# A change to a kernel

A Trainium2 kernel in raw Bass. Each change is traced through the code before it is run; then its result is given, and at the end why.

## The inputs

From the reference program:

~~~python
D_MODEL = 1024
BATCH = 1
SEQ = 512
DEPTH = 2
N_META = 16
MIX_WIDTH = D_MODEL
DIFF_WIDTH = MIX_WIDTH // 2
FOX_WIDTH = MIX_WIDTH - DIFF_WIDTH
DIFF_QK_DIM = 64
DIFF_V_DIM = 2 * DIFF_QK_DIM
DIFF_HEADS = DIFF_WIDTH // DIFF_V_DIM
FOX_HEAD_DIM = 64
FOX_HEADS = FOX_WIDTH // FOX_HEAD_DIM
ROPE_THETA = 10000.0
Q_BLOCK = 128
NORM_EPS = 1e-6
SPLITS = (DIFF_HEADS * 2 * DIFF_QK_DIM, DIFF_HEADS * 2 * DIFF_QK_DIM, DIFF_WIDTH, DIFF_WIDTH,
          FOX_WIDTH, FOX_WIDTH, FOX_WIDTH, FOX_WIDTH, FOX_HEADS)
PROJ_WIDTH = sum(SPLITS)
GRID_W = 64
CTX_LEN = 256
N_MIXERS = 4
ROPE_BASE = 10000.0
NEG_INF = -1e30
NA_HEADS = 16
NA_HEAD_DIM = D_MODEL // NA_HEADS
NA_WIN_ROWS = 8
NA_WIN_COLS = 16
RW_HEAD = 64
RW_HEADS = D_MODEL // RW_HEAD
RW_DECAY_LORA = 64
RW_ICLR_LORA = 64
RW_GATE_LORA = 128
RW_GN_EPS = 64e-5
MLA_HEADS = 16
MLA_Q_RANK = 384
MLA_KV_RANK = 256
MLA_NOPE = 64
MLA_ROPE = 32
MLA_V = 64
SWA_Q_HEADS = 16
SWA_KV_HEADS = 4
SWA_HEAD_DIM = 64
def setup_inputs(seed=0):
    out = dict(first_inputs(seed))
    for name, value in second_inputs(seed + 1).items():
        if name != "x":
            out[name + "_2"] = value
    return out
def setup_inputs(seed=0):
    import zlib
    import numpy as np
    out = dict(_drawn_inputs(seed))
    spreads = {}
    factors = {'subln_g': 5.066,
     'na_q_g_2': 8.0,
     'na_k_g_2': 8.0,
     'na_rpb_2': 5.027,
     'rw_w1_2': 6.646,
     'rw_w2_2': 6.873,
     'rw_ln_g_2': 3.751,
     'rw_ln_b_2': 21.844}
    for name, (base, spread) in spreads.items():
        noise = np.random.default_rng([zlib.crc32(name.encode()), seed]).standard_normal(out[name].shape)
        drawn = base * np.exp(spread * noise) if base else spread * noise
        out[name] = jnp.asarray(drawn.astype(out[name].dtype))
    for name, factor in factors.items():
        out[name] = (out[name] * factor).astype(out[name].dtype)
    return out
~~~

## The kernel

This version passes the check below. Parts that the changes do not touch are left out, as marked.

~~~python
from contextlib import ExitStack, contextmanager
import math
import numpy as np
import concourse.bass as bass
import concourse.mybir as mybir
F32 = mybir.dt.float32
ALU = mybir.AluOpType
ACT = mybir.ActivationFunctionType
AX = mybir.AxisListType
P = 128
BANK = 512
BANKS = 8
D = 1024
KD = D // P
SEQ = 512
LT = SEQ // P
# ... lines 17 to 19 left out
DEPTH = 2
EPS = 1e-6
HEAD = 64
CHUNK = 512
SLOTS = 3
# ... lines 25 to 30 left out
def bank(k, b, n=BANK, first=0):
    return k.psum[:, b * BANK + first:b * BANK + first + n]
@contextmanager
def stage(k, names):
    k.stage_no += 1
    sems = {n: k.nc.alloc_semaphore(f"{n}_{k.stage_no}") for n in names.split()}
    with k.nc.Block() as block:
        yield block, Named(sems)
    k.nc.clear_and_free_semaphores(list(sems.values()))
    k.nc.all_engine_barrier()
class Chain:
    def __init__(self, eng, sem, base=0):
        self.eng, self.sem, self.base, self.n = eng, sem, base, 0
    def __call__(self, ins):
        self.n += 1
        ins.then_inc(self.sem, 1)
        self.eng.wait_ge(self.sem, self.base + self.n)
def load_chunk(k, sp, c):
    slot = c % SLOTS
    for place, src in k.chunks[c]:
        sp.dma_start(place(k.ring[:, slot]), src).then_inc(k.chunk_loaded[slot], 16)
def feed(k, sp, c0, product, ends):
    for n, end in enumerate(ends):
        if c0 + n + SLOTS < len(k.chunks):
            sp.wait_ge(product, end)
            load_chunk(k, sp, c0 + n + SLOTS)
def chunk_here(k, pe, c):
    total = 16 * sum(len(k.chunks[x]) for x in range(c % SLOTS, c + 1, SLOTS))
    pe.wait_ge(k.chunk_loaded[c % SLOTS], total)
    return k.ring[:, c % SLOTS]
def columns(w, n):
    src = w[:, n * CHUNK:(n + 1) * CHUNK].rearrange("(a p) n -> p a n", p=P)
    return [(lambda slot: slot, src)]
def turn_count(segs):
    return len(segs) * KD
def turn_tensor(k, pe, s, src, segs, strided=False):
    j = 0
    block = lambda rows, t, a: src[0:rows, t, a * P:(a + 1) * P]
    if strided:
        block = lambda rows, t, a: src[0:rows, t, :].rearrange("r (f a) -> r a f", a=KD)[:, a, :]
    for tiles, rows, _ in segs:
# ... lines 72 to 81 left out
def turn_out(k, eng, s, dst, segs, scale, shift, mine, grid=False):
    j = 0
    for g, (tiles, rows, col) in enumerate(segs):
# ... lines 85 to 99 left out
def turn(k, src, dst, segs, scale=None, shift=None):
    with stage(k, "turned act_turned dve_turned") as (block, s):
        @block.tensor
        def _(pe):
            turn_tensor(k, pe, s, src, segs)
        @block.scalar
        def _(act):
            turn_out(k, act, s, dst, segs, scale, shift, 0)
        @block.vector
        def _(dve):
            turn_out(k, dve, s, dst, segs, scale, shift, 1)
def norm_turn(k, src, xn, dst, segs, scale, shift=None, strided=False, grid=False):
    nc = k.nc
    tiles = [(t, rows) for ts, rows, _ in segs for t in ts]
    with ExitStack() as mem, stage(k, "cleared summed rooted inverted normed turned act_turned dve_turned") as (block, s):
        junk = mem.enter_context(nc.sbuf_tensor(f"junk{k.stage_no}", [P, D], F32))
        stat = mem.enter_context(nc.sbuf_tensor(f"stat{k.stage_no}", [P, 3, 8], F32))
        @block.gpsimd
        def _(pool):
            nc.gpsimd.memset(stat[:, 0, :], 1.0).then_inc(s.cleared, 1)
# ... lines 120 to 131 left out
        def _(dve):
            dve.wait_ge(s.rooted, 1)
            nc.vector.reciprocal(stat[:, 2, :], stat[:, 1, :]).then_inc(s.inverted, 1)
            dve.wait_ge(s.inverted, 1)
            for n, (t, rows) in enumerate(tiles):
                nc.vector.tensor_scalar(xn[0:rows, t, :], src[0:rows, t, :], stat[0:rows, 2, n:n + 1], None,
                                        ALU.mult).then_inc(s.normed, 1)
            turn_out(k, dve, s, dst, segs, scale, shift, 1, grid)
        @block.tensor
        def _(pe):
            pe.wait_ge(s.normed, len(tiles))
            turn_tensor(k, pe, s, xn, segs, strided)
TOK = SEQ + NMETA
HSEGS = [(list(range(LT)), P, 0), ([LT], NMETA, SEQ)]
# ... lines 146 to 193 stand in the diff
                        last = nc.tensor.matmul(bank(k, b), uT[:, a, t * P:(t + 1) * P], w[:, a, :], **st)
                    else:
                        for q in range(META_PARTS):
# ... lines 197 to 235 stand in the diff
    lam_init = 0.8 - 0.6 * math.exp(-0.3 * l)
    with ExitStack() as mem, stage(k, "mirrored rotated act_step dve_step summed gated lam_exp") as (block, s):
        room = spare[:, :, :].rearrange("p a b -> p (a b)")
# ... lines 239 to 242 left out
        def _(sp):
            sp.wait_ge(s.summed, 2)
            sp.dma_start(k.decay_rows[l], ncum[:, :]).then_inc(k.decay_stored, 16)
            sp.wait_ge(k.decay_stored, 16 * (l + 1))
            sp.dma_start(nb, k.decay_rows[l].partition_broadcast(P)).then_inc(k.decay_here, 16)
        @block.tensor
        def _(pe):
            for j in range(8):
                if j >= 4:
                    pe.wait_ge(s.rotated, j - 3)
                nc.tensor.matmul(bank(k, 2 * (j % 4)), k.rope_mirror[:, :], qkT[:, j, 0:SEQ], start=True, stop=True)
                nc.tensor.matmul(bank(k, 2 * (j % 4) + 1, NMETA), k.rope_mirror[:, :], qkT[:, j, SEQ:TOK],
                                 start=True, stop=True).then_inc(s.mirrored, 1)
        @block.scalar
        def _(act):
            act.wait_ge(s.dve_step, 2)
            nc.scalar.activation(lam[:, 2:4], lam[:, 0:2], ACT.Exp).then_inc(s.lam_exp, 1)
            chain = Chain(act, s.act_step)
            chain(nc.scalar.activation(work[:, 0, :], zf[:, :], ACT.Abs))
            chain(nc.scalar.activation(work[:, 1, :], work[:, 0, :], ACT.Exp, scale=-1.0))
            chain(nc.scalar.activation(work[:, 0, :], work[:, 1, :], ACT.Ln, bias=1.0))
            for t, rows in HTILES:
                nc.scalar.activation(Z[0:rows, t, :], Z[0:rows, t, :], ACT.Silu).then_inc(s.gated, 1)
# ... lines 266 to 292 left out
    pairs = []
# ... lines 294 to 300 left out
    pairs = hybrid_pairs()
# ... lines 302 to 309 left out
        sb = lambda n, shape: mem.enter_context(nc.sbuf_tensor(f"{n}{k.stage_no}", shape, F32))
# ... lines 311 to 336 left out
            def _(sp):
                copy_bias(k, sp)
# ... lines 339 to 568 left out
        sb = lambda n, shape: mem.enter_context(nc.sbuf_tensor(f"{n}{k.stage_no}", shape, F32))
# ... lines 570 to 572 left out
        def _(pool):
            nc.gpsimd.memset(stat[:, 0, :], 1.0).then_inc(s.cleared, 1)
# ... lines 575 to 593 left out
        def _(act):
            act.wait_ge(s.summed, len(tiles))
            nc.scalar.activation(stat[:, 1, :], stat[:, 0, :], ACT.Sqrt, bias=EPS, scale=1.0 / P).then_inc(s.rooted, 1)
def add_projection(k, srcT, tiles, X, gate=None, held=()):
    nc = k.nc
    c0 = k.c
    jobs = [(n, t, rows) for n in range(2) for t, rows in tiles]
# ... lines 601 to 604 left out
        def _(sp):
            for c in held:
                if c < len(k.chunks):
                    load_chunk(k, sp, c)
            feed(k, sp, c0, s.product, [len(tiles) * (n + 1) for n in range(2)])
# ... lines 610 to 632 left out
def hybrid_layer(k, l):
    nc = k.nc
    last = l == DEPTH - 1
    with ExitStack() as mem:
        sb = lambda n, shape: mem.enter_context(nc.sbuf_tensor(f"h{l}_{n}", shape, F32))
        uT = sb("uT", [P, KD, TOK])
        O = sb("O", [P, 5, D])
        norm_turn(k, k.X, O, uT, HSEGS, lambda g, a: k.norm_cols[:, l, a:a + 1])
        with ExitStack() as inner:
            sbi = lambda n, shape: inner.enter_context(nc.sbuf_tensor(f"h{l}_{n}", shape, F32))
            qkT = sbi("qkT", [P, 16, TOK])
            V = sbi("V", [P, 5, D])
            Z = sbi("Z", [P, 5, D])
# ... lines 646 to 652 stand in the diff
            hybrid_attend(k, l, qkT, V, Z, O, lam, nb, free, not last)
            tiles = HTILES[:LT] if last else HTILES
# ... lines 655 to 658 left out
        add_projection(k, uT, tiles, k.X, held=[k.c + 2])
def second_start(k, tiles, norm):
    nc = k.nc
    with ExitStack() as mem, stage(k, "here scaled summed rooted step gain_here") as (block, s):
        sb = lambda n, shape: mem.enter_context(nc.sbuf_tensor(f"{n}{k.stage_no}", shape, F32))
        junk, stat, gain = sb("junk", [P, D]), sb("stat", [P, 3, LT]), sb("gain", [P, D])
        @block.sync
        def _(sp):
# ... lines 667 to 672 stand in the diff
        @block.scalar
        def _(act):
            if not norm:
                return
            for t in range(LT):
                if t:
                    act.wait_ge(s.summed, t)
                nc.scalar.activation(junk[:, :], k.X[:, t, :], ACT.Square,
                                     accum_out=stat[:, 0, t:t + 1]).then_inc(s.summed, 1)
            act.wait_ge(s.summed, LT)
            nc.scalar.activation(stat[:, 1, :], stat[:, 0, :], ACT.Sqrt, bias=EPS, scale=1.0 / D).then_inc(s.rooted, 1)
        @block.vector
        def _(dve):
# ... lines 686 to 693 left out
            dve.wait_ge(s.here, 16 * (len(tiles) + CT))
            nc.vector.tensor_scalar(k.na_q_cols[:, :], k.na_q_cols[:, :], HEAD ** -0.5, None, ALU.mult).then_inc(s.scaled, 1)
# ... lines 696 to 770 stand in the diff
REL_ROWS, REL_COLS = 2 * WIN_ROWS - 1, 2 * WIN_COLS - 1
GRID_ROWS = SEQ // GRID
# ... lines 773 to 775 left out
TABLE = GRID * REL_ROWS
SHIFTS = (WIN_COLS - 1) * REL_ROWS + GRID_ROWS - 1
COPY = TABLE + SHIFTS + 8
# ... lines 779 to 782 left out
NA_PAIRS = NA_HEADS // 2
def copy_bias(k, sp):
    for h in range(NA_HEADS):
        src = bass.AP(tensor=k.d["na_table"].tensor, offset=h * TABLE, ap=[[0, WIN_COLS], [0, GRID_ROWS], [1, TABLE]])
        dst = bass.AP(tensor=k.bias_rows.tensor, offset=h * P * COPY,
                      ap=[[GRID_ROWS * COPY + REL_ROWS, WIN_COLS], [COPY + 1, GRID_ROWS], [1, TABLE]])
# ... lines 789 to 797 left out
        at = v * (WIN_COLS // 2)
        last = k.nc.gpsimd.tensor_tensor(bias(h)[:, v, :].rearrange("p (x r) -> p x r", r=GRID_ROWS), table[:, at:at + STRIP, 0:GRID_ROWS],
                                         k.na_mask[:, v, :].unsqueeze(2).to_broadcast([P, STRIP, GRID_ROWS]), ALU.add)
# ... lines 801 to 803 left out
    c0 = k.c
    n_tiles = LT + CT
    heads = CHUNK // HEAD
    jobs = [(n, t) for n in range(6) for t in range(n_tiles)]
    N, NV = len(jobs), 2 * n_tiles
    FIRST_BANKS = 4
    half = KD // 2
# ... lines 811 to 819 left out
        sb = lambda n, shape: mem.enter_context(nc.sbuf_tensor(f"{n}{k.stage_no}", shape, F32))
# ... lines 821 to 839 left out
        def _(pool):
            pool.wait_ge(s.product, n_tiles * 5)
            nc.gpsimd.memset(zeros, 0.0).then_inc(s.cleared, 1)
            for h in range(2):
                shade_bias(k, pool, h, raw, bias)
# ... lines 845 to 927 left out
def neighbour_attend(k, qT, kT, V, V_between, oT, room, prob, probT):
    nc = k.nc
    tiles = LT + CT
    units = [(p, t) for p in range(NA_PAIRS) for t in range(tiles)]
    N = len(units)
    raw, bias, zeros = room
    with ExitStack() as mem, stage(k, "scored peaked exped inverted normed flipped copied valued stored") as (block, s):
# ... lines 935 to 953 left out
        def _(sp):
            for h in range(2, NA_HEADS):
                load_bias(k, sp, h, raw)
        @block.gpsimd
        def _(pool):
            for h in range(2, NA_HEADS):
                if h >= 4:
                    pool.wait_ge(s.peaked, last_latent(h // 2 - 2))
                shade_bias(k, pool, h, raw, bias)
# ... lines 963 to 1049 left out
        def _(act):
# ... lines 1051 to 1056 left out
            def copy(x):
                if x >= 2:
                    act.wait_ge(s.valued, x - 1)
                for m in range(2):
                    act.wait_ge(s.flipped, 2 * x + m + 1)
                    nc.scalar.activation(probT[:, x % 2, m, 0:extent(x)], bank(k, 4 + m, extent(x)), ACT.Copy).then_inc(s.copied, 1)
            for x in range(N + 2):
                if x < N:
# ... lines 1065 to 1079 stand in the diff
        slot = lambda n: k.ring[:, (k.c + n) % SLOTS].rearrange("p a b -> p (a b)")
        shades, probs = slot(7), slot(8)
# ... lines 1082 to 1089 left out
        room = (raw, bias, zeros)
# ... lines 1091 to 1093 left out
        wide = lambda at: probs[:, at:at + pair].rearrange("p (m e) -> p m e", m=2)
# ... lines 1095 to 1098 left out
EXPERTS = 16
CAP_L, CAP_C = 2 * SEQ // EXPERTS, 2 * CTX // EXPERTS
ROUND = 4
HALF_K = KD // 2
# ... lines 1103 to 1106 left out
    rows = "(p a) n -> p a n" if j < 4 else "(a p) n -> p a n"
# ... lines 1108 to 1116 left out
        sb = lambda n, shape: mem.enter_context(nc.sbuf_tensor(f"{n}{k.stage_no}", shape, F32))
        stat = sb("stat", [P, 2, 8])
        affT, left, rank = sb("affT", [EXPERTS, TOK2]), sb("left", [EXPERTS, TOK2]), sb("rank", [EXPERTS, TOK2])
        ones = sb("ones", [EXPERTS, SEQ])
# ... lines 1121 to 1123 left out
        def _(sp):
            for t, _ in tiles:
                sp.dma_start(k.rows[t * P:(t + 1) * P, :], xn[:, t, :]).then_inc(k.rows_stored, 16)
            for t, _ in tiles:
                sp.dma_start(sums[t * P:(t + 1) * P, :], k.X[:, t, :]).then_inc(k.sums_stored, 16)
# ... lines 1129 to 1145 left out
        def _(act):
            act.wait_ge(s.step, 4)
            nc.scalar.activation(raw[:, :, :], raw[:, :, :], ACT.Exp).then_inc(s.exped, 1)
# ... lines 1149 to 1181 left out
def experts(k, l, aff, slot, sums, room_a, room_b, with_ctx):
    nc = k.nc
    c0 = k.c
# ... lines 1185 to 1195 left out
    wide = lambda r: slice(r.at * streams[0].width, r.at * streams[0].width + r.width)
# ... lines 1197 to 1203 left out
    onehot, at = carve(flat_a, 0, 2, nt, P)
    pair, at = carve(flat_a, at, 2, nt, 2)
    gate, at = carve(flat_a, at, ROUND, 4)
    xinT, at = carve(flat_a, at, 2, KD, M)
    hidT, at = carve(flat_a, at, KD, M)
    assert at <= (LT + CT) * D
    xg, at = carve(flat_b, 0, 2, D)
    y, at = carve(flat_b, at, 2, D)
    hid, at = carve(flat_b, at, W)
    silu, at = carve(flat_b, at, W)
    labels, at = carve(flat_b, at, 2 * P + LT + CT)
# ... lines 1215 to 1218 left out
    with ExitStack() as mem, stage(k, "labels_here labelled onehot placed listed begun even_here odd_here xin_flipped xin_ready up silued hid_ready flipped "
                                      "hid_copied down y_ready scattered weighted reloaded") as (block, s):
        index = mem.enter_context(nc.sbuf_tensor(f"index{k.stage_no}", [P, ROUND], mybir.dt.int32))
# ... lines 1222 to 1351 left out
        def _(dve):
# ... lines 1353 to 1360 left out
            def list_tokens(x):
                for r in streams:
                    rows = slice(r.first, r.first + r.n)
                    nc.vector.tensor_copy(index[rows, x:x + 1], bank(k, 7, 1, INDEX_AT + 2 * r.at)[rows, :])
                nc.vector.tensor_copy(gate[:, x, 0:2 * NS], bank(k, 7, 2 * NS, INDEX_AT)).then_inc(s.listed, 1)
# ... lines 1366 to 1372 stand in the diff
                        last = nc.vector.tensor_tensor(rows(h, r), got, col(GAIN, h, r), ALU.mult)
                last.then_inc(s.weighted, 1)
                dve.wait_ge(s.weighted, part + 1)
# ... lines 1376 to 1380 left out
            for b in range(2):
                nc.vector.tensor_copy(pair[:, b, :, 0:1], token_id.unsqueeze(2)).then_inc(s.labelled, 1)
# ... lines 1383 to 1390 left out
            with dve.Fori(0, EXPERTS // ROUND) as it:
                for x in range(ROUND):
# ... lines 1393 to 1405 left out
                    for r in streams:
                        for q in range(r.parts):
                            mine, cols = slice(q * r.n, (q + 1) * r.n), slice(q * r.width, (q + 1) * r.width)
# ... lines 1409 to 1413 left out
def expert_layer(k, l, with_ctx):
    nc = k.nc
    A, B, C, E = k.big
    feat = lambda buf: buf[:, :, :].rearrange("p a b -> p (a b)").rearrange("p (a b) -> p a b", a=KD)
# ... lines 1418 to 1424 stand in the diff
        route(k, l, feat(B), A, sums, aff, slot, tiles)
        experts(k, l, aff, slot, sums, C, E, with_ctx)
CH = 64
PAIRS = 8
# ... lines 1429 to 1444 left out
    halves = lambda name: [columns(d[name][0], n) for n in range(2)]
    return [lora1] + halves("rw_w_r_2") + halves("rw_w_v_2") + halves("rw_w_k_2") + [lora2, [], []] + halves("rw_w_o_2")
def rwkv_project(k, hT, xx, bufs, tw, ta, tg, R, V, K):
    nc = k.nc
    c0 = k.c
# ... lines 1450 to 1452 left out
    jobs = [(0, 0, 0, t) for t in tokens] + [(1, 0, 2 * CH, t) for t in tokens] + [(2, 0, 4 * CH, tokens[0])]
# ... lines 1454 to 1456 left out
    end = [max(j for j, x in enumerate(jobs) if x[0] == m) + 1 for m in range(6)]
    chunk_end = [max(j for j, x in enumerate(jobs) if x[1] == c) + 1 for c in range(7)]
# ... lines 1459 to 1465 stand in the diff
                h, x = hT[:, :, first:first + n], xx[:, :, first:first + n]
# ... lines 1467 to 1488 left out
        def _(act):
            out(k, act, s, jobs, range(len(jobs)), 0, tw, ta, tg, R, V, K)
# ... lines 1491 to 1509 left out
        m, c, at, moving = jobs[j]
# ... lines 1511 to 1513 left out
        done = (s.act_out, s.dve_out)[mine]
        got = bank(k, j % BANKS)
# ... lines 1516 to 1527 left out
        dst = {0: tw, 1: ta, 2: tg}.get(m)
        dst = dst[:, first:first + n] if dst is not None else (R if m == 3 else K)[:, f, first:first + n]
# ... lines 1530 to 1542 left out
        def _(sp):
            sp.dma_start(head_spread, k.d["head_spread"]).then_inc(s.table_here, 16)
            sp.dma_start(k.x_saved, k.X[:, 0:LT, :]).then_inc(s.saved, 16)
            sp.wait_ge(s.saved, 16)
# ... lines 1547 to 1619 left out
    pairs = lambda t, z: own(t, z).rearrange("p (a x) -> p a x", a=PAIRS)
# ... lines 1621 to 1707 left out
                def after(who, z, it, name):
                    wait(ev[who][z].sem, ev[who][z].value(it, name))
# ... lines 1710 to 1830 left out
                def after(who, z, it, name):
                    act.wait_ge(ev[who][z].sem, ev[who][z].value(it, name))
# ... lines 1833 to 1900 left out
                def after(who, z, it, name):
                    dve.wait_ge(ev[who][z].sem, ev[who][z].value(it, name))
# ... lines 1903 to 2045 left out
        def _(pool):
            nc.gpsimd.tensor_tensor(v3, v3, over(bonus[:, :, :].rearrange("p c a -> p (c a)")), ALU.mult).then_inc(s.bonused, 1)
# ... lines 2048 to 2099 left out
        def _(sp):
            for c in range(k.c, k.c + 3):
                if c + SLOTS < len(k.chunks):
                    load_chunk(k, sp, c + SLOTS)
    k.c += 3
def rwkv_layer(k):
    nc = k.nc
# ... lines 2107 to 2113 stand in the diff
        twc, tac = sb("twc", [P, CH]), sb("tac", [P, CH])
        d_end = sb("d_end", [P, DIRS * PAIRS])
# ... lines 2116 to 2118 left out
        V = flat(C).rearrange("p (c a i) -> p c a i", c=TOK2 // CH, a=PAIRS)
        rwkv_project(k, feat(A), feat(E), (feat(B), feat(C)), tw, ta, tg, R, V, feat(E))
        K, KK = feat(E), feat(A)
# ... lines 2122 to 2125 left out
        room = [left[:, 0:D], left[:, D:2 * D], k.gates[:, 1, :], k.gates[:, 3, :]]
# ... lines 2127 to 2130 left out
        room = flat(A)
# ... lines 2132 to 2137 left out
def weight_chunks(d, layers):
    chunks = []
    for l in range(DEPTH):
        if f"hybrid{l}" in layers:
# ... lines 2142 to 2151 stand in the diff
            chunks += rwkv_chunks(d)
        if f"moe{l}" in layers:
            chunks += [[(half_rows, expert_chunk(d, l, e, j))] for e in range(EXPERTS) for j in range(W_CHUNKS)]
    return chunks
# ... lines 2156 to 2164 stand in the diff
    "a0_cols": [P, DIRS * PAIRS], "running": [P, DIRS, 2 * CH], "before_m": [P, DIRS, CH],
    "upto_m": [P, DIRS, CH], "eye2": [P, CH], "head_ones": [P, P],
# ... lines 2167 to 2172 left out
def resident(k, mem, shapes):
    tiles = {n: mem.enter_context(k.nc.sbuf_tensor(f"{n}_sb", s, F32)) for n, s in shapes.items()}
    k.update(tiles)
    return tiles
def load_resident(k, sp, tiles, here):
    total = 0
    for name, t in tiles.items():
        src = k.d[name]
        if name == "lam_vec":
            src = src.partition_broadcast(P)
        sp.dma_start(t[:], src).then_inc(here, 16)
        total += 16
    return total
def build(nc, d, out, layers):
    k = Named(nc=nc, d=d, stage_no=0, c=0)
    k.chunks = weight_chunks(d, layers)
# ... lines 2189 to 2194 stand in the diff
    k.sums = nc.dram_tensor("sums", [TOK2, D], F32).ap()
    k.out = out[0]
    k.rows_stored, k.sums_stored, k.n_stored = nc.alloc_semaphore("rows_stored"), nc.alloc_semaphore("sums_stored"), 0
    k.x_saved = nc.dram_tensor("x_saved", [P, LT, D], F32).ap()
    with ExitStack() as mem:
        k.psum = mem.enter_context(nc.psum_tensor("psum", [P, BANKS * BANK], F32))
        k.ring = mem.enter_context(nc.sbuf_tensor("ring", [P, SLOTS, KD, CHUNK], F32))
# ... lines 2202 to 2210 stand in the diff
                    for t in range(LT):
                        sp.dma_start(k.X[:, t, :], d["x"][0, t * P:(t + 1) * P, :]).then_inc(s.here, 16)
                    sp.dma_start(k.X[0:NMETA, LT, :], d["meta_tokens"]).then_inc(s.here, 16)
# ... lines 2214 to 2219 stand in the diff
                    for l in range(DEPTH):
                        init = 0.8 - 0.6 * math.exp(-0.3 * l)
                        nc.vector.tensor_scalar(k.subln_cols[:, l, :], k.subln_cols[:, l, :], 1.0 - init, None,
                                                ALU.mult).then_inc(s.scaled, 1)
# ... lines 2224 to 2226 left out
        with ExitStack() as second:
            sb = lambda n, shape: second.enter_context(nc.sbuf_tensor(n, shape, F32))
# ... lines 2229 to 2240 stand in the diff
                    rwkv_layer(k)
# ... lines 2242 to 2248 left out
        def _(sp):
            for t in range(LT):
                sp.dma_start(k.out[t * P:(t + 1) * P, :], k.X[:, t, :]).then_inc(s.stored, 16)
            sp.wait_ge(s.stored, 16 * LT)
def host_arrays(inputs):
# ... lines 2254 to 2256 left out
    half = HEAD // 2
# ... lines 2258 to 2270 left out
    cols = lambda v: np.ascontiguousarray(np.moveaxis(v.reshape(v.shape[:-1] + (-1, P)), -1, 0))
# ... lines 2272 to 2275 left out
    a["w_forget"] = np.ascontiguousarray(a["w_in"][:, :, 4096:].reshape(DEPTH, KD, P, FOX_HEADS).transpose(2, 0, 1, 3))
# ... lines 2277 to 2283 stand in the diff
    inside = (c[None, :] >= start) & (c[None, :] < start + WIN_COLS)
# ... lines 2285 to 2325 left out
~~~

## The check

Each version is built for the chip and then run in the instruction-level simulator with its race detector on. The run must end, and the outputs must be finite and agree with the reference within bounds. A version can fail by a data race, a semaphore race, a deadlock, NaN or inf, wrong values, a read of memory that it has not written, or a refusal by the build. The simulator fills memory that was never written with NaN and refuses most reads of bytes that still belong to an earlier tile.

## Change 1, to the kernel above

~~~diff
--- before.py
+++ after.py
@@ -146,48 +146,144 @@
 HTILES = [(t, P) for t in range(LT)] + [(LT, NMETA)]
 DIFF_HEADS = 4
 FOX_HEADS = 8
-def hybrid_project(k, l, uT, qkT, V, Z, zf):
+def mod_schedule():
+    wide = [j for j in range(FEATURE_JOBS)] + [FEATURE_JOBS + j for j in range(4 * len(HTILES)) if HTILES[j % len(HTILES)][1] == P]
+    units = {}
+    n = 0
+    for i, j in enumerate(wide):
+        count = 4 if FEATURE_JOBS <= i < FEATURE_JOBS + 6 else 3
+        units[j] = list(range(n, min(n + count, MOD_UNITS)))
+        n += len(units[j])
+    sums = {}
+    for j, mine in units.items():
+        for u in mine:
+            if u % KD == KD - 1:
+                sums.setdefault(j + 1, []).append(u // KD)
+    return units, sums
+FEATURE_JOBS = 16
+MOD_CHUNKS = 12
+MOD_UNITS = MOD_CHUNKS * KD
+MOD_BUFS = 4
+MOD_X = {0: 0, 1: 1, 3: 2, 4: 3}
+def hybrid_project(k, l, uT, qkT, V, Z, zf, spare):
     nc = k.nc
     c0 = k.c
-    jobs = 16
+    jobs = FEATURE_JOBS
     rows_jobs = 4 * len(HTILES)
     NH = TOK // 2
     halves = [slice(h * NH, (h + 1) * NH) for h in range(2)]
     META_PARTS = 4
     meta_part = lambda q: slice(q * P // META_PARTS, q * P // META_PARTS + NMETA)
     meta_cols = lambda q: slice(q * CHUNK // META_PARTS, (q + 1) * CHUNK // META_PARTS)
-    with stage(k, "wf_here product act_out dve_out") as (block, s):
+    SLOTS_F, SLOTS_R = 3, 5
+    units, sums = mod_schedule()
+    room = spare[:, :, :].rearrange("p a b -> p (a b)")
+    ada = lambda u: room[:, u % MOD_BUFS * CHUNK:(u % MOD_BUFS + 1) * CHUNK]
+    acc = lambda n: room[:, (MOD_BUFS + 2 * (n % 2)) * CHUNK:(MOD_BUFS + 2 * (n % 2) + 2) * CHUNK].rearrange("p (r e) -> p r e", r=2)
+    QW = CHUNK // 2
+    gate_at = (MOD_BUFS + 4) * CHUNK
+    gate_row = lambda i: room[:, gate_at + i % 2 * QW:gate_at + (i % 2 + 1) * QW]
+    gate_chunks = [n for n in range(MOD_CHUNKS) if n // 2 not in MOD_X]
+    ends = [4 * (n + 1) for n in range(4)] + [jobs + 1 + len(HTILES) * (n + 1) for n in range(3)]
+    with stage(k, "wf_here product act_out dve_out ada_here0 ada_here1 ada_here2 ada_here3 gate_bias0 gate_bias1 acc summed gate_made gate_out") as (block, s):
+        ada_here = [s[f"ada_here{n}"] for n in range(MOD_BUFS)]
+        gate_bias = [s.gate_bias0, s.gate_bias1]
         @block.sync
         def _(sp):
-            feed(k, sp, c0, s.product, [4 * (n + 1) for n in range(4)]
-                 + [jobs + 1 + len(HTILES) * (n + 1) for n in range(3)])
+            w = k.d["ada_w_2"][l]
+            def load_unit(u):
+                n, a = u // KD, u % KD
+                if u >= MOD_BUFS:
+                    sp.wait_ge(s.acc, 2 * (u - MOD_BUFS) + 2)
+                sp.dma_start(ada(u), w[a * P:(a + 1) * P, n * CHUNK:(n + 1) * CHUNK]).then_inc(ada_here[u % MOD_BUFS], 16)
+            def load_gate_bias(i):
+                at = gate_chunks[i] * CHUNK
+                for q in range(4):
+                    src = k.d["ada_b_2"][l, at + q % 2 * QW:at + (q % 2 + 1) * QW]
+                    sp.dma_start(gate_row(i)[q * P // 4:(q + 1) * P // 4, :], src.partition_broadcast(P // 4)).then_inc(gate_bias[i % 2], 16)
+            def store_gate(i):
+                n = gate_chunks[i]
+                sp.wait_ge(s.gate_out, i + 1)
+                dst = k.gate_rows[l, n // 6 * 2:n // 6 * 2 + 2, n % 2 * CHUNK:(n % 2 + 1) * CHUNK].rearrange("r (h e) -> r h e", h=2)
+                for r in range(2):
+                    sp.dma_start(dst[r], gate_row(i)[r * P // 2:(r + 1) * P // 2:P // 4, :]).then_inc(k.gates_stored, 16)
+            for u in range(MOD_BUFS):
+                load_unit(u)
+            for i in range(2):
+                load_gate_bias(i)
+            done, n_gate = 0, 0
+            for j in range(jobs + rows_jobs):
+                made = j + 1 + (j >= jobs)
+                for u in units.get(j, ()):
+                    if u + MOD_BUFS < MOD_UNITS:
+                        load_unit(u + MOD_BUFS)
+                if done < len(ends) and made == ends[done]:
+                    if c0 + done + SLOTS < len(k.chunks):
+                        sp.wait_ge(s.product, ends[done])
+                        load_chunk(k, sp, c0 + done + SLOTS)
+                    done += 1
+                for n in sums.get(j - 1, ()):
+                    if n in gate_chunks:
+                        store_gate(n_gate)
+                        if n_gate + 2 < len(gate_chunks):
+                            sp.wait_ge(k.gates_stored, 32 * (len(gate_chunks) * l + n_gate + 1))
+                            load_gate_bias(n_gate + 2)
+                        n_gate += 1
+            assert done == len(ends) and n_gate == len(gate_chunks)
         @block.tensor
         def _(pe):
+            def add_up(n):
+                pe.wait_ge(s.acc, 2 * KD * (n + 1))
+                sec, half = n // 2, n % 2
+                if sec not in MOD_X:
+                    i = gate_chunks.index(n)
+                    if i:
+                        pe.wait_ge(s.gate_out, i)
+                    for q in range(4):
+                        last = nc.tensor.matmul(bank(k, 1, QW)[q * P // 4:(q + 1) * P // 4, :], k.ones[:, :],
+                                                acc(n)[:, q // 2, q % 2 * QW:(q % 2 + 1) * QW], start=True, stop=True)
+                    last.then_inc(s.summed, 1)
+                    return
+                for r in range(2):
+                    part = acc(n)[:, r, :]
+                    for a in range(KD // 2 if sec < 3 else KD):
+                        if sec < 3:
+                            col, block_of, rows = half * KD // 2 + a, part[:, a * P:(a + 1) * P], slice(0, P)
+                        else:
+                            col, block_of = a, part.rearrange("p (f a) -> p a f", a=KD)[:, a, :]
+                            rows = slice(half * P // 2, (half + 1) * P // 2)
+                        last = nc.tensor.matmul(bank(k, 0, 1, (MOD_X[sec] * KD + col) * 2 + r)[rows, :], block_of, k.ones[:, 0:1],
+                                                start=True, stop=True)
+                last.then_inc(s.summed, 1)
             for j in range(jobs):
                 c, f = c0 + j // 4, j % 4
                 w = chunk_here(k, pe, c)
-                if j >= 4:
-                    pe.wait_ge(s.act_out, j - 3)
-                    pe.wait_ge(s.dve_out, j - 3)
+                if j >= SLOTS_F:
+                    pe.wait_ge(s.act_out, j - SLOTS_F + 1)
+                    pe.wait_ge(s.dve_out, j - SLOTS_F + 1)
                 for a in range(KD):
                     st = dict(start=a == 0, stop=a == KD - 1)
                     for h in range(2):
-                        last = nc.tensor.matmul(bank(k, 2 * (j % 4) + h, NH), w[:, a, f * P:(f + 1) * P], uT[:, a, halves[h]], **st)
+                        last = nc.tensor.matmul(bank(k, 2 + 2 * (j % SLOTS_F) + h, NH), w[:, a, f * P:(f + 1) * P],
+                                                uT[:, a, halves[h]], **st)
                 last.then_inc(s.product, 1)
+                for n in sums.get(j, ()):
+                    add_up(n)
             pe.wait_ge(s.act_out, jobs)
             pe.wait_ge(s.dve_out, jobs)
+            pe.wait_ge(s.gate_out, sum(n in gate_chunks for j in range(jobs) for n in sums.get(j, ())))
             wf = k.w_forget[:, l]
             for a in range(KD):
                 st = dict(start=a == 0, stop=a == KD - 1)
                 for h in range(2):
-                    last = nc.tensor.matmul(bank(k, h, NH)[0:FOX_HEADS, :], wf[:, a, :], uT[:, a, halves[h]], **st)
+                    last = nc.tensor.matmul(bank(k, (1, 7)[h], NH)[0:FOX_HEADS, :], wf[:, a, :], uT[:, a, halves[h]], **st)
             last.then_inc(s.product, 1)
             for j in range(rows_jobs):
                 c, (t, rows) = c0 + 4 + j // len(HTILES), HTILES[j % len(HTILES)]
                 w = chunk_here(k, pe, c)
-                b = 2 + j % 6
-                if j >= 6:
-                    pe.wait_ge((s.act_out, s.dve_out)[j % 2], jobs + 1 + (j - 6) // 2 + 1)
+                b = 2 + j % SLOTS_R
+                if j >= SLOTS_R:
+                    pe.wait_ge((s.act_out, s.dve_out)[(j - SLOTS_R) % 2], jobs + 1 + (j - SLOTS_R) // 2 + 1)
                 for a in range(KD):
                     st = dict(start=a == 0, stop=a == KD - 1)
                     if rows == P:
@@ -197,39 +293,71 @@
                             last = nc.tensor.matmul(bank(k, b, CHUNK // META_PARTS)[meta_part(q), :], uT[:, a, SEQ:TOK],
                                                     w[:, a, meta_cols(q)], **st)
                 last.then_inc(s.product, 1)
-        def rows_out(eng, mine):
+                for n in sums.get(jobs + j, ()):
+                    if n in gate_chunks:
+                        pe.wait_ge(s.act_out, jobs + 1)
+                    add_up(n)
+        def rows_out(eng, mine, after):
             for j in range(rows_jobs):
-                if j % 2 != mine:
-                    continue
-                n, (t, rows) = j // len(HTILES), HTILES[j % len(HTILES)]
-                eng.wait_ge(s.product, jobs + 1 + j + 1)
-                got = bank(k, 2 + j % 6)
-                out = (V, V, Z, Z)[n][0:rows, t, (n % 2) * CHUNK:(n % 2 + 1) * CHUNK]
-                pairs = [(out, got)]
-                if rows < P:
-                    pairs = [(out[:, meta_cols(q)], got[meta_part(q), 0:CHUNK // META_PARTS]) for q in range(META_PARTS)]
-                for into, part in pairs:
-                    last = nc.scalar.activation(into, part, ACT.Copy) if mine == 0 else nc.vector.tensor_copy(into, part)
-                last.then_inc((s.act_out, s.dve_out)[mine], 1)
+                if j % 2 == mine:
+                    n, (t, rows) = j // len(HTILES), HTILES[j % len(HTILES)]
+                    eng.wait_ge(s.product, jobs + 1 + j + 1)
+                    got = bank(k, 2 + j % SLOTS_R)
+                    out = (V, V, Z, Z)[n][0:rows, t, (n % 2) * CHUNK:(n % 2 + 1) * CHUNK]
+                    pairs = [(out, got)]
+                    if rows < P:
+                        pairs = [(out[:, meta_cols(q)], got[meta_part(q), 0:CHUNK // META_PARTS]) for q in range(META_PARTS)]
+                    for into, part in pairs:
+                        last = nc.scalar.activation(into, part, ACT.Copy) if mine == 0 else nc.vector.tensor_copy(into, part)
+                    last.then_inc((s.act_out, s.dve_out)[mine], 1)
+                after(jobs + j)
         @block.scalar
         def _(act):
             for j in range(jobs):
                 act.wait_ge(s.product, j + 1)
-                nc.scalar.mul(qkT[:, j, halves[0]], bank(k, 2 * (j % 4), NH), (0.125, 1.0)[j // 4 % 2]).then_inc(s.act_out, 1)
+                nc.scalar.mul(qkT[:, j, halves[0]], bank(k, 2 + 2 * (j % SLOTS_F), NH), (0.125, 1.0)[j // 4 % 2]).then_inc(s.act_out, 1)
             act.wait_ge(s.product, jobs + 1)
-            nc.scalar.activation(zf[:, halves[0]], bank(k, 0, NH)[0:FOX_HEADS, :], ACT.Identity,
+            nc.scalar.activation(zf[:, halves[0]], bank(k, 1, NH)[0:FOX_HEADS, :], ACT.Identity,
                                  bias=k.b_forget[:, l:l + 1]).then_inc(s.act_out, 1)
-            rows_out(act, 0)
+            rows_out(act, 0, lambda j: None)
         @block.vector
         def _(dve):
+            def modulate(j):
+                for u in units.get(j, ()):
+                    n, a = u // KD, u % KD
+                    if a == 0 and n >= 2:
+                        dve.wait_ge(s.summed, n - 1)
+                    dve.wait_ge(ada_here[u % MOD_BUFS], 16 * (u // MOD_BUFS + 1))
+                    for r in range(2):
+                        into, by = acc(n)[:, r, :], k.cond_silu[:, a, r:r + 1]
+                        if a == 0:
+                            nc.vector.tensor_scalar(into, ada(u), by, None, ALU.mult).then_inc(s.acc, 1)
+                        else:
+                            dve.wait_ge(s.acc, 2 * u + r - 1)
+                            nc.vector.scalar_tensor_tensor(into, ada(u), by, into, ALU.mult, ALU.add).then_inc(s.acc, 1)
+                for n in sums.get(j - 1, ()):
+                    if n in gate_chunks:
+                        i = gate_chunks.index(n)
+                        dve.wait_ge(s.summed, n + 1)
+                        dve.wait_ge(gate_bias[i % 2], 64 * (i // 2 + 1))
+                        nc.vector.tensor_tensor(gate_row(i), bank(k, 1, QW), gate_row(i), ALU.add).then_inc(s.gate_out, 1)
             for j in range(jobs):
                 dve.wait_ge(s.product, j + 1)
-                nc.vector.tensor_scalar(qkT[:, j, halves[1]], bank(k, 2 * (j % 4) + 1, NH), (0.125, 1.0)[j // 4 % 2], None,
+                nc.vector.tensor_scalar(qkT[:, j, halves[1]], bank(k, 2 + 2 * (j % SLOTS_F) + 1, NH), (0.125, 1.0)[j // 4 % 2], None,
                                         ALU.mult).then_inc(s.dve_out, 1)
+                modulate(j)
             dve.wait_ge(s.product, jobs + 1)
-            nc.vector.tensor_scalar(zf[:, halves[1]], bank(k, 1, NH)[0:FOX_HEADS, :], k.b_forget[:, l:l + 1], None,
+            nc.vector.tensor_scalar(zf[:, halves[1]], bank(k, 7, NH)[0:FOX_HEADS, :], k.b_forget[:, l:l + 1], None,
                                     ALU.add).then_inc(s.dve_out, 1)
-            rows_out(dve, 1)
+            rows_out(dve, 1, modulate)
+            dve.wait_ge(s.summed, MOD_CHUNKS)
+            cols = k.mod_cols[l][:, :, :, :]
+            chain = Chain(dve, s.gate_made)
+            chain(nc.vector.tensor_tensor(cols, bank(k, 0, 64).rearrange("p (s a r) -> p s a r", s=4, a=KD),
+                                          k.mod_bias[:, l].unsqueeze(3).to_broadcast([P, 4, KD, 2]), ALU.add))
+            for x, g in ((GAIN, k.norm1_cols), (2 + GAIN, k.norm2_cols)):
+                chain(nc.vector.scalar_tensor_tensor(cols[:, x], cols[:, x], 1.0,
+                                                     g[:, l, :].unsqueeze(2).to_broadcast([P, KD, 2]), ALU.add, ALU.mult))
     k.c += 8
 def hybrid_prepare(k, l, qkT, Z, zf, ncum, lam, spare, nb):
     nc = k.nc
@@ -646,7 +774,7 @@
             zf = sbi("zf", [FOX_HEADS, TOK])
             ncum = sbi("ncum", [FOX_HEADS, TOK])
             lam = sbi("lam", [P, 8])
-            hybrid_project(k, l, uT, qkT, V, Z, zf)
+            hybrid_project(k, l, uT, qkT, V, Z, zf, O)
             nb = uT[:, :, :]
             hybrid_prepare(k, l, qkT, Z, zf, ncum, lam, O, nb)
             free = k.ring[:, (k.c + 2) % SLOTS].rearrange("p a b -> p (a b)")
@@ -667,6 +795,10 @@
             if norm:
                 sp.dma_start(gain[:, :], k.d["final_g"].partition_broadcast(P)).then_inc(s.gain_here, 16)
             total = load_resident(k, sp, tiles, s.here)
+            sp.wait_ge(k.gates_stored, DEPTH * 128)
+            for g in range(4):
+                sp.dma_start(k.gates[:, g, :], k.gate_rows[0, g].partition_broadcast(P)).then_inc(k.gates_here, 16)
+            sp.wait_ge(k.gates_here, 64)
             for t in range(CT):
                 sp.dma_start(k.X[:, LT + t, :], k.d["ctx_2"][0, t * P:(t + 1) * P, :]).then_inc(s.here, 16)
             sp.wait_ge(s.here, total + 16 * CT)
@@ -696,75 +828,7 @@
 TOK2 = SEQ + CTX
 SEGS2 = [(list(range(LT)), P, 0), (list(range(LT, LT + CT)), P, SEQ)]
 TILES2 = [(t, P) for t in range(LT + CT)]
-SECTIONS = 6
 SHIFT, GAIN = 0, 1
-def modulation(k, l):
-    nc = k.nc
-    c0 = k.c
-    n_chunks = SECTIONS * D // CHUNK
-    mods = k.big[0][0:2, :, :].rearrange("p a b -> p (a b)")
-    offset = k.big[1][0:2, :, :].rearrange("p a b -> p (a b)")
-    PARTS = 4
-    PW, CW = P // PARTS, CHUNK // PARTS
-    with stage(k, "bias_here cond_ready product moved added turned columned gate_made gate_out step") as (block, s):
-        @block.sync
-        def _(sp):
-            sp.dma_start(offset, k.d["ada_b_2"][l].partition_broadcast(2)).then_inc(s.bias_here, 16)
-            feed(k, sp, c0, s.product, range(1, n_chunks + 1))
-        @block.scalar
-        def _(act):
-            nc.scalar.activation(k.cond_silu[:, :, :], k.cond[:, :, :], ACT.Silu).then_inc(s.cond_ready, 1)
-            for j in range(8):
-                act.wait_ge(s.gate_made, j + 1)
-                nc.scalar.activation(k.gates[:, j // 2, j % 2 * CHUNK:(j % 2 + 1) * CHUNK], bank(k, j % 4),
-                                     ACT.Copy).then_inc(s.gate_out, 1)
-        @block.tensor
-        def _(pe):
-            pe.wait_ge(s.cond_ready, 1)
-            for n in range(n_chunks):
-                w = chunk_here(k, pe, c0 + n)
-                if n >= 6:
-                    pe.wait_ge(s.added, n - 5)
-                for a in range(KD):
-                    for q in range(PARTS):
-                        last = nc.tensor.matmul(bank(k, n % 6, CW)[q * PW:q * PW + 2, :], k.cond_silu[:, a, :],
-                                                w[:, a, q * CW:(q + 1) * CW], start=a == 0, stop=a == KD - 1)
-                last.then_inc(s.product, 1)
-            pe.wait_ge(s.added, n_chunks)
-            for x, sec in enumerate((0, 1, 3, 4)):
-                for a in range(KD):
-                    at = sec * D + a * P
-                    part = mods[:, at:at + P]
-                    if sec >= 3:
-                        part = mods[:, sec * D:(sec + 1) * D].rearrange("r (f a) -> r a f", a=KD)[:, a, :]
-                    last = nc.tensor.transpose(bank(k, 6, 2, (x * KD + a) * 2), part, k.ident[0:2, 0:2])
-            last.then_inc(s.turned, 1)
-            for j in range(8):
-                g, half = j // 2, j % 2
-                at = (2, 5)[g // 2] * D + half * CHUNK
-                if j >= 4:
-                    pe.wait_ge(s.gate_out, j - 3)
-                nc.tensor.matmul(bank(k, j % 4), k.pick_row[:, g % 2, :], mods[:, at:at + CHUNK],
-                                 start=True, stop=True).then_inc(s.gate_made, 1)
-        @block.vector
-        def _(dve):
-            dve.wait_ge(s.bias_here, 16)
-            for n in range(n_chunks):
-                dve.wait_ge(s.product, n + 1)
-                for q in range(PARTS):
-                    last = nc.vector.tensor_copy(mods[:, n * CHUNK + q * CW:n * CHUNK + (q + 1) * CW],
-                                                 bank(k, n % 6, CW)[q * PW:q * PW + 2, :])
-                last.then_inc(s.moved, 1)
-                dve.wait_ge(s.moved, n + 1)
-                m = mods[:, n * CHUNK:(n + 1) * CHUNK]
-                nc.vector.tensor_tensor(m, m, offset[:, n * CHUNK:(n + 1) * CHUNK], ALU.add).then_inc(s.added, 1)
-            dve.wait_ge(s.turned, 1)
-            chain = Chain(dve, s.step)
-            chain(nc.vector.tensor_copy(k.mod_cols[:, :, :, :].rearrange("p s a r -> p (s a r)"), bank(k, 6, 64)))
-            for x, g in ((1, k.norm1_cols), (3, k.norm2_cols)):
-                chain(nc.vector.scalar_tensor_tensor(k.mod_cols[:, x, :, :], k.mod_cols[:, x, :, :], 1.0,
-                                                     g[:, l, :].unsqueeze(2).to_broadcast([P, KD, 2]), ALU.add, ALU.mult))
-    k.c += n_chunks
 NA_HEADS = 16
 GRID = 64
 WIN_ROWS, WIN_COLS = 8, 16
@@ -1065,15 +1129,15 @@
                     exponent(x)
                 if x >= 2:
                     copy(x - 2)
-def modulated_norm(k, which, xn, dst, segs, grid=False):
-    col = lambda x: lambda g, a: k.mod_cols[:, 2 * which + x, a, g:g + 1]
+def modulated_norm(k, l, which, xn, dst, segs, grid=False):
+    col = lambda x: lambda g, a: k.mod_cols[l][:, 2 * which + x, a, g:g + 1]
     norm_turn(k, k.X, xn, dst, segs, col(GAIN), col(SHIFT), strided=which == 1, grid=grid)
 def neighbour_layer(k, j):
     nc = k.nc
     A, B, C, V = k.big
     flat = lambda buf: buf[:, :, :].rearrange("p a b -> p (a b)")
     feat = lambda buf: flat(buf).rearrange("p (a b) -> p a b", a=KD)
-    modulated_norm(k, 0, B, feat(A), SEGS2, grid=True)
+    modulated_norm(k, j, 0, B, feat(A), SEGS2, grid=True)
     with ExitStack() as mem:
         sb = lambda n, shape: mem.enter_context(nc.sbuf_tensor(f"na_{n}", shape, F32))
         V_between = sb("V_between", [P, LT - 1, D])
@@ -1366,7 +1430,7 @@
             def modulate(part, b):
                 dve.wait_ge(s.xin_flipped, part + 1)
                 rows = lambda h, r: xinT[:, b, h * HALF_K:(h + 1) * HALF_K, r.first:r.first + r.n]
-                col = lambda c, h, r: k.mod_cols[:, 2 + c, h * HALF_K:(h + 1) * HALF_K, r.at].unsqueeze(2).to_broadcast([P, HALF_K, r.n])
+                col = lambda c, h, r: k.mod_cols[l][:, 2 + c, h * HALF_K:(h + 1) * HALF_K, r.at].unsqueeze(2).to_broadcast([P, HALF_K, r.n])
                 for h in range(2):
                     for r in streams:
                         got = bank(k, 6 + h, HALF_K * M).rearrange("p (a m) -> p a m", a=HALF_K)[:, :, r.first:r.first + r.n]
@@ -1418,7 +1482,7 @@
     segs = SEGS2 if with_ctx else SEGS2[:1]
     tiles = TILES2 if with_ctx else TILES2[:LT]
     sums = k.sums if with_ctx else k.out
-    modulated_norm(k, 1, A, feat(B), segs)
+    modulated_norm(k, l, 1, A, feat(B), segs)
     with ExitStack() as mem:
         aff = mem.enter_context(nc.sbuf_tensor(f"aff{l}", [P, LT + CT, EPAD], F32))
         slot = mem.enter_context(nc.sbuf_tensor(f"slot{l}", [P, LT + CT, EPAD], F32))
@@ -1459,7 +1523,10 @@
     with stage(k, "shifted mixed product act_out dve_out") as (block, s):
         @block.sync
         def _(sp):
+            for g in (0, 2):
+                sp.dma_start(k.gates[:, g, :], k.gate_rows[1, g].partition_broadcast(P)).then_inc(k.gates_here, 16)
             feed(k, sp, c0, s.product, chunk_end)
+            sp.wait_ge(k.gates_here, 96)
         @block.vector
         def _(dve):
             for first, n in tokens:
@@ -2107,7 +2174,7 @@
     A, B, C, E = k.big
     flat = lambda buf: buf[:, :, :].rearrange("p a b -> p (a b)")
     feat = lambda buf: flat(buf).rearrange("p (a b) -> p a b", a=KD)
-    modulated_norm(k, 0, B, feat(A), SEGS2)
+    modulated_norm(k, 1, 0, B, feat(A), SEGS2)
     with ExitStack() as mem:
         sb = lambda n, shape: mem.enter_context(nc.sbuf_tensor(f"rw_{n}", shape, F32))
         R = sb("R", [P, KD, SEQ])
@@ -2142,10 +2209,8 @@
             w = d["w_in"][l]
             chunks += [columns(w, n) for n in (0, 1, 4, 5, 2, 6, 3, 7)]
             chunks += [columns(d["w_out"][l], n) for n in range(2)]
-    p = {n: d[n + "_2"] for n in ("ada_w", "na_w_qkv", "na_w_o")}
+    p = {n: d[n + "_2"] for n in ("na_w_qkv", "na_w_o")}
     for l in range(DEPTH):
-        if f"ada{l}" in layers:
-            chunks += [columns(p["ada_w"][l], n) for n in range(SECTIONS * D // CHUNK)]
         if l == 0 and "na" in layers:
             chunks += [columns(p["na_w_qkv"][0], n) for n in (4, 5, 2, 3, 0, 1)] + [columns(p["na_w_o"][0], n) for n in range(2)]
         if l == 1 and "rwkv" in layers:
@@ -2156,9 +2221,9 @@
 RESIDENT = {
     "ident": [P, P],
     "norm_cols": [P, DEPTH, KD],
+    "cond": [P, KD, 2], "norm1_cols": [P, DEPTH, KD], "norm2_cols": [P, DEPTH, KD], "mod_bias": [P, DEPTH, 4, KD],
 }
 SECOND_RESIDENT = {
-    "cond": [P, KD, 2], "norm1_cols": [P, DEPTH, KD], "norm2_cols": [P, DEPTH, KD], "pick_row": [2, 2, P],
     "na_q_cols": [P, 1], "na_k_cols": [P, 1], "na_mask": [P, VARIANTS, STRIP],
     "router": [P, DEPTH, KD, EXPERTS],
     "mix_cols": [P, 6, KD], "kk_cols": [P, KD], "ka_cols": [P, PAIRS], "rk_cols": [P, PAIRS],
@@ -2189,6 +2254,8 @@
     k.bias_rows = nc.dram_tensor("bias_rows", [NA_HEADS, P, COPY], F32).ap()
     k.bias_stored = nc.alloc_semaphore("bias_stored")
     k.bias_here, k.shaded = nc.alloc_semaphore("bias_here"), nc.alloc_semaphore("bias_shaded")
+    k.gate_rows = nc.dram_tensor("gate_rows", [DEPTH, 4, D], F32).ap()
+    k.gates_stored, k.gates_here = nc.alloc_semaphore("gates_stored"), nc.alloc_semaphore("gates_here")
     k.decay_rows = nc.dram_tensor("decay_rows", [DEPTH, FOX_HEADS, TOK], F32).ap()
     k.decay_stored, k.decay_here = nc.alloc_semaphore("decay_stored"), nc.alloc_semaphore("decay_here")
     k.rows = nc.dram_tensor("rows", [TOK2, D], F32).ap()
@@ -2202,9 +2269,12 @@
         k.X = mem.enter_context(nc.sbuf_tensor("X", [P, LT + CT, D], F32))
         k.chunk_loaded = [nc.alloc_semaphore(f"chunk_loaded{n}") for n in range(SLOTS)]
         always = resident(k, mem, RESIDENT)
+        k.mod_cols = [mem.enter_context(nc.sbuf_tensor(f"mod_cols{l}", [P, 4, KD, 2], F32)) for l in range(DEPTH)]
+        k.cond_silu = mem.enter_context(nc.sbuf_tensor("cond_silu", [P, KD, 2], F32))
+        k.ones = mem.enter_context(nc.sbuf_tensor("ones", [P, P // 4], F32))
         with ExitStack() as first:
             mine = resident(k, first, HYBRID_RESIDENT)
-            with stage(k, "here scaled") as (block, s):
+            with stage(k, "here scaled ones_set cond_ready") as (block, s):
                 @block.sync
                 def _(sp):
                     total = load_resident(k, sp, {**always, **mine}, s.here)
@@ -2214,6 +2284,15 @@
                     for c in range(min(SLOTS, len(k.chunks))):
                         load_chunk(k, sp, c)
                     sp.wait_ge(s.here, total + 16 * (LT + 1))
+                    sp.wait_ge(s.ones_set, 1)
+                    sp.wait_ge(s.cond_ready, 1)
+                @block.gpsimd
+                def _(pool):
+                    nc.gpsimd.memset(k.ones[:, :], 1.0).then_inc(s.ones_set, 1)
+                @block.scalar
+                def _(act):
+                    act.wait_ge(s.here, 16 * (len(always) + len(mine) + LT + 1))
+                    nc.scalar.activation(k.cond_silu[:, :, :], k.cond[:, :, :], ACT.Silu).then_inc(s.cond_ready, 1)
                 @block.vector
                 def _(dve):
                     dve.wait_ge(s.here, 16 * (len(always) + len(mine) + LT + 1))
@@ -2229,12 +2308,8 @@
             mine = resident(k, second, SECOND_RESIDENT)
             k.big = [sb(f"big{n}", [P, LT + CT, D]) for n in range(4)]
             k.gates = sb("gates", [P, 4, D])
-            k.mod_cols = sb("mod_cols", [P, 4, KD, 2])
-            k.cond_silu = sb("cond_silu", [P, KD, 2])
             second_start(k, mine, "final" in layers)
             for l in range(DEPTH):
-                if f"ada{l}" in layers:
-                    modulation(k, l)
                 if l == 0 and "na" in layers:
                     neighbour_layer(k, 0)
                 if l == 1 and "rwkv" in layers:
@@ -2277,7 +2352,9 @@
     a["cond"] = cols(np.stack([a["c_2"][0], a["c_ctx_2"]], axis=0)).transpose(0, 2, 1).copy()
     a["norm1_cols"] = cols(a["norm1_g_2"])
     a["norm2_cols"] = np.ascontiguousarray(a["norm2_g_2"].reshape(DEPTH, P, KD).transpose(1, 0, 2))
-    a["pick_row"] = np.repeat(np.eye(2, dtype=f)[:, :, None], P, axis=2)
+    b = a["ada_b_2"].reshape(DEPTH, 6, D)
+    a["mod_bias"] = np.ascontiguousarray(np.stack([b[:, x].reshape(DEPTH, KD, P).transpose(2, 0, 1) for x in (0, 1)]
+                                                  + [b[:, x].reshape(DEPTH, P, KD).transpose(1, 0, 2) for x in (3, 4)], axis=2))
     a["na_q_cols"], a["na_k_cols"] = (np.tile(a[n].T, (2, 1)) for n in ("na_q_g_2", "na_k_g_2"))
     c = np.arange(GRID)
     start = np.clip(c - WIN_COLS // 2, 0, GRID - WIN_COLS)[:, None]
~~~

### Trace

1. The diff, in order.
 - `mod_schedule` and constants: 12 chunks of 8 units, 96 in all.
 - `hybrid_project`: `spare` (O) holds 4 `ada` slots, 2 `acc` buffers and 2 `gate_row` halves. Features use banks 2..7, forget uses 1 and 7, rows use 2..6, columns use bank 0 and gates use bank 1. New semaphores are `ada_here*`, `gate_bias*`, `acc`, `summed`, `gate_made`, `gate_out`.
 - `hybrid_layer` passes O.
 - `second_start` and `rwkv_project` load `k.gates` from `gate_rows`.
 - `modulation` goes, with its ring chunks. `mod_cols` becomes a list per layer.
 - Residents, `ones`, `cond_silu`, the start stage and host `mod_bias` change.

2. Does the schedule cover all units? `wide` has 16 + 16 jobs. Jobs 0..15 take 48 units, i = 16..21 take 24, and i = 22..29 take 24, giving 96. The sum keys for n = 0..11 are 3, 6, 8, 11, 14, 16, 18, 20, 23, 27, 30, 33. The last gate is handled at `modulate(34)`, below 36. All are reached, one chunk per key.

3. Accumulator. For u, r the earlier increments number 2u + r. The previous write to the same half is increment 2(u-1) + r + 1 = 2u + r - 1, exactly the value waited for. At u = 16 (n = 2, a = 0) `dve.wait_ge(s.summed, n - 1)` waits for 1, which is chunk 0's PE reads. At u = 88 (n = 11) it waits for 10, given at key 27, while DVE is at j = 29. Closed.

4. `ada` slots. `load_unit(4)` waits for acc 2, and unit 95 goes to slot 3 after acc 184, which is unit 91's last increment. DVE waits for 16 * (u // 4 + 1), 384 for the last, with one DMA in flight per semaphore. No partial count can mix.

5. Could SP, PE and DVE block one another? Unit u is loaded in the job of u - 4, never the same job, since a job has at most 4 units. At j = 15 SP loads, waits for product 16, then stores gate 0, which needs DVE `modulate(15)` and PE key 14. At j = 20, `made` = 22 and PE row job 4 produces it. PE key 30 (chunk 10) needs `gate_out` 2, which DVE gives at `modulate(17)`. The seven ends (4, 8, 12, 16, 22, 27, 32) are all met. No cycle.

6. PSUM. Feature job 3 reuses banks 2, 3 after outs of at least 1. Forget projections use 1 and 7 after outs 16 and `gate_out` 1 (chunk 4, key 14). Chunk 5 comes at key 16, after row job 0, and waits for `act_out` 17, so ScalarE has left bank 1. Gate i waits for `gate_out` i. DVE reads bank 0 only after `summed` 12. Row job 5 waits for ScalarE's 18th output, which is row job 0's. No bank is shared unordered.

7. Matmul flags. Each sum is one matmul with `start=True`. That clears bits and not data, as the Trainium skill's PSUM page states, so the other columns of bank 0 survive.

8. Column values. Sections 0, 1: `col = half * KD // 2 + a`, giving 0..3 and 4..7. Sections 3, 4 put 64 features on partitions 0..63 or 64..127, matching d = p*8 + a and the `mod_bias` reshape. Largest column is (3*8+7)*2+1 = 63. `mod_bias` stacks to [P, 2, 4, 8]. GAIN columns add 1 and multiply by the norm gains, as before.

9. Gate values. Quadrant q holds row q // 2, half q % 2. The bias loads use the same halves. The store takes partitions 0, 32 for r = 0 and 64, 96 for r = 1. Destination rows are 0, 1 for chunks 4, 5 and 2, 3 for chunks 10, 11, the order of the old `k.gates`. `gates_stored` gains 32 per gate, 128 per layer, and `second_start` waits for 256. RWKV reloads rows 0 and 2 and waits for 64 + 32 = 96. Correct.

10. New residents. `ones` is set and `cond_silu` made in the start stage, and SP waits for both. ScalarE waits for every load, with `len(always)` including the new names. Two `mod_cols` of 256 bytes each, plus small tables, add about 1.1 KiB; the first phase's total is not formable. Operands are fp32, with one PSUM tensor input at most.

11. What orders the gate stores with later writes of O? `store_gate` issues two DMAs reading `gate_row(i)`, at columns 4096..4607 of the flattened O, which is O tile 4, columns 0..511, partitions 0, 32, 64, 96. For i = 0, 1 SP then waits for `gates_stored` 32 and 64, because a bias reload follows. For i = 2, 3 the condition `n_gate + 2 < len(gate_chunks)` is 4 < 4, then 5 < 4: no wait. The stage ends with four stores possibly in flight; the printed `stage` clears only its own semaphores and issues an engine barrier.

12. Is there a later wait before those bytes are rewritten? `hybrid_prepare` takes O as scratch at once; its room layout is left out. O is then passed to `hybrid_attend`, whose writes are also left out. The printed layer 1 call `norm_turn(k, k.X, O, uT, HSEGS, ...)` writes `xn[0:rows, t, :]` with t = 4, rows = 16, so partition 0, columns 4096..5119. `h1_uT` and `h1_O` are allocated after layer 0's are freed, in the same order and sizes, so presumably at the same address. The first later wait on `gates_stored` is 32 * (4 + 0 + 1) = 160 in layer 1's project stage, after that norm.

13. Could another SP wait stand in? SP waits for `decay_stored` after a later DMA. The Trainium skill's DMA page says completion is not FIFO per issuing engine and that the full count of the DMA's own semaphore is the available ordering. So the decay wait does not prove the gate reads finished. Elapsed time makes corruption unlikely, but the accesses stay unordered on the printed lines.

14. Weighing. Schedule, banks, accumulation and layouts close by count. The open point is the unwaited read of `gate_row` by the stores of gates 2 and 3 against later writes of O. The forecast is a reported data race, with some chance that a left-out wait or the detector's view of the SP queue orders it.

Verdict before the run: it fails with a data race (chance of passing: 46 in 100).

### Result

The version passed the check. It also gave the right result on a Trainium2 chip.

## Why change 1 passed

A near version failed with a semaphore race:

~~~text
SemaphoreRace: DVE (I-1298) waits for semaphore $116 ada_here_3 >= 16, which can be met by SP (I-259) (incremented it to 16) and also by SP (I-262) (incremented it to 64): on hardware the wait may pass after either.
~~~

From that version to this one:

~~~diff
--- before.py
+++ after.py
@@ -186,5 +186,7 @@
     gate_chunks = [n for n in range(MOD_CHUNKS) if n // 2 not in MOD_X]
     ends = [4 * (n + 1) for n in range(4)] + [jobs + 1 + len(HTILES) * (n + 1) for n in range(3)]
-    with stage(k, "wf_here product act_out dve_out ada_here gate_bias acc summed gate_made gate_out") as (block, s):
+    with stage(k, "wf_here product act_out dve_out ada_here0 ada_here1 ada_here2 ada_here3 gate_bias0 gate_bias1 acc summed gate_made gate_out") as (block, s):
+        ada_here = [s[f"ada_here{n}"] for n in range(MOD_BUFS)]
+        gate_bias = [s.gate_bias0, s.gate_bias1]
         @block.sync
         def _(sp):
@@ -194,10 +196,10 @@
                 if u >= MOD_BUFS:
                     sp.wait_ge(s.acc, 2 * (u - MOD_BUFS) + 2)
-                sp.dma_start(ada(u), w[a * P:(a + 1) * P, n * CHUNK:(n + 1) * CHUNK]).then_inc(s.ada_here, 16)
+                sp.dma_start(ada(u), w[a * P:(a + 1) * P, n * CHUNK:(n + 1) * CHUNK]).then_inc(ada_here[u % MOD_BUFS], 16)
             def load_gate_bias(i):
                 at = gate_chunks[i] * CHUNK
                 for q in range(4):
                     src = k.d["ada_b_2"][l, at + q % 2 * QW:at + (q % 2 + 1) * QW]
-                    sp.dma_start(gate_row(i)[q * P // 4:(q + 1) * P // 4, :], src.partition_broadcast(P // 4)).then_inc(s.gate_bias, 16)
+                    sp.dma_start(gate_row(i)[q * P // 4:(q + 1) * P // 4, :], src.partition_broadcast(P // 4)).then_inc(gate_bias[i % 2], 16)
             def store_gate(i):
                 n = gate_chunks[i]
@@ -326,5 +328,5 @@
                     if a == 0 and n >= 2:
                         dve.wait_ge(s.summed, n - 1)
-                    dve.wait_ge(s.ada_here, 16 * (u + 1))
+                    dve.wait_ge(ada_here[u % MOD_BUFS], 16 * (u // MOD_BUFS + 1))
                     for r in range(2):
                         into, by = acc(n)[:, r, :], k.cond_silu[:, a, r:r + 1]
@@ -338,5 +340,5 @@
                         i = gate_chunks.index(n)
                         dve.wait_ge(s.summed, n + 1)
-                        dve.wait_ge(s.gate_bias, 64 * (i + 1))
+                        dve.wait_ge(gate_bias[i % 2], 64 * (i // 2 + 1))
                         nc.vector.tensor_tensor(gate_row(i), bank(k, 1, QW), gate_row(i), ALU.add).then_inc(s.gate_out, 1)
             for j in range(jobs):
~~~

The easiest break was in SP's loads ahead. Four `ada` loads are issued before DVE consumes one. The near version let all four raise `s.ada_here`, and DVE waited `16 * (u + 1)`. Its message says `>= 16` could be met by I-259 (to 16) or I-262 (to 64). I-259 and I-262 are likely the first and fourth loads.

The DMA page gives the rule: two DMAs in flight must not share a semaphore when a wait asks for less than their joint total, since the later one's engine increments can fill the earlier one's count. Here `ada_here[u % MOD_BUFS]` gives each slot its own. `sp.wait_ge(s.acc, 2 * (u - MOD_BUFS) + 2)` lets unit 4 load only after DVE has used unit 0, so each count of `16 * (u // MOD_BUFS + 1)` has one meaning.

Two gate biases, eight DMAs, also start together. `gate_bias[i % 2]` separates them. The four DMAs of one bias share a semaphore, but DVE waits for their full 64. Bias 2 follows `gate_out` 1 and `gates_stored` 32, so its wait for 128 is equally unambiguous.

Accumulator, bank and value counts hold on recount. The printed code does not show what orders the last gate stores before O's next writer. The pass shows only that the checker found no fault there.

The trace in hindsight. Step 14 went wrong. Step 11 correctly found that gates 2 and 3 get no `gates_stored` wait inside layer 0's project stage. Step 12 then called the address of layer 1's O "presumably" the same, and took its `norm_turn` write as a conflict. Step 14 turned that into a forecast. An absent semaphore wait was weighed as a probable race, without establishing what the stage end and `k.nc.all_engine_barrier()` order. Step 13's DMA rule is too wide here: within one ring a later packet's write does come after an earlier packet's read, so the decay wait covers the gate reads on every ring that both DMAs use.

Step 4 recounted the `ada` slots well, yet no step counted `gate_bias`. The printed `load_gate_bias(0)` and `load_gate_bias(1)` put eight DMAs in flight, and `64 * (i // 2 + 1)` on alternating semaphores settles them. That, with step 4, was the real hazard of this change, and it closes.

To carry over. When a change prefetches several DMAs into rotating slots, check that each slot has its own semaphore, that the wait is the full count for that slot, and that the next load into it follows the consumer of the previous one.
